# A change to a kernel

A Trainium2 kernel in Tile for eight cores. Each change is traced through the code before it is run; then its result is given, and at the end why.

## The inputs

From the reference program:

~~~python
D_MODEL = 1024
BATCH = 1
SEQ = 512
DEPTH = 2
HEAD_DIM = 64
N_HEADS = D_MODEL // HEAD_DIM
A_GROUPS = ((128, 1), (512, 4), (2048, 16))
A_HEADS_PER_GROUP = N_HEADS // 4
A_HEADS = A_HEADS_PER_GROUP * len(A_GROUPS)
B_HEADS = N_HEADS - A_HEADS
GRID_W = 64
NA_ROWS_MAX = 8
NA_COLS = 16
NA_QCOLS = 16
T5_BUCKETS = 32
T5_MAX_DIST = 1024
CONV_WIDTH = 31
N_EXPERTS = 16
N_GROUPS = 4
TOP_K = 2
D_EXPERT = 512
ALPHA = (2 * DEPTH) ** 0.25
BETA = (8 * DEPTH) ** -0.25
LN_EPS = 1e-5
NEG = -1e30
kernel_name = "hybrid_dilated_natten_conformer_moe_encoder"
_drawn_inputs = setup_float32
def setup_float32(seed: int = 0) -> dict:
    key = jax.random.key(0)
    ks = jax.random.split(key, 24)
    f32 = jnp.float32
    d = D_MODEL
    n_even = (DEPTH + 1) // 2
    n_odd = DEPTH // 2
    def nrm(k, shape, scale):
        return jax.random.normal(k, shape, f32) * scale
    return {
        'x': nrm(ks[0], (BATCH, SEQ, d), 1.0),
        'w_in_attn': nrm(ks[1], (n_even, d, 3 * d), d ** -0.5),
        'w_out_attn': nrm(ks[2], (n_even, d, d), d ** -0.5 * BETA),
        'rel_bias': nrm(ks[3], (T5_BUCKETS, A_HEADS), 0.2),
        'rpb_2d': nrm(ks[4], (n_even, B_HEADS, 2 * NA_ROWS_MAX - 1, 2 * NA_COLS - 1), 0.2),
        'w_pw1': nrm(ks[5], (n_odd, d, 2 * d), d ** -0.5),
        'b_pw1': nrm(ks[6], (n_odd, 2 * d), 0.02),
        'w_dw': nrm(ks[7], (n_odd, CONV_WIDTH, d), CONV_WIDTH ** -0.5),
        'b_dw': nrm(ks[8], (n_odd, d), 0.02),
        'conv_ln_g': 1.0 + nrm(ks[9], (n_odd, d), 0.05),
        'conv_ln_b': nrm(ks[10], (n_odd, d), 0.02),
        'w_pw2': nrm(ks[11], (n_odd, d, d), d ** -0.5 * BETA),
        'b_pw2': nrm(ks[12], (n_odd, d), 0.02),
        'ln_mix_g': 1.0 + nrm(ks[13], (DEPTH, d), 0.05),
        'ln_mix_b': nrm(ks[14], (DEPTH, d), 0.02),
        'ln_ffn_g': 1.0 + nrm(ks[15], (DEPTH, d), 0.05),
        'ln_ffn_b': nrm(ks[16], (DEPTH, d), 0.02),
        'w_router': nrm(ks[17], (d, N_EXPERTS), d ** -0.5),
        'router_bias': nrm(ks[18], (N_EXPERTS,), 0.01),
        'w_gate': nrm(ks[19], (DEPTH, N_EXPERTS, d, D_EXPERT), d ** -0.5),
        'w_up': nrm(ks[20], (DEPTH, N_EXPERTS, d, D_EXPERT), d ** -0.5),
        'w_down': nrm(ks[21], (DEPTH, N_EXPERTS, D_EXPERT, d), D_EXPERT ** -0.5 * BETA),
    }
def setup_float32(seed=0):
    import zlib
    import numpy as np
    out = dict(_drawn_inputs(seed))
    spreads = {}
    factors = {'rel_bias': 3.398,
     'rpb_2d': 3.16,
     'b_pw1': 8.0,
     'b_dw': 3.338,
     'conv_ln_b': 3.807,
     'b_pw2': 3.007,
     'conv_ln_g': 2.758}
    for name, (base, spread) in spreads.items():
        noise = np.random.default_rng([zlib.crc32(name.encode()), seed]).standard_normal(out[name].shape)
        drawn = base * np.exp(spread * noise) if base else spread * noise
        out[name] = __import__('jax').numpy.asarray(drawn.astype(out[name].dtype))
    for name, factor in factors.items():
        out[name] = (out[name] * factor).astype(out[name].dtype)
    return out
def setup_inputs():
    return {k: jnp.asarray(v).astype(jnp.bfloat16) for k, v in setup_float32(0).items()}
~~~

## The kernel

This version passes the check below.

~~~python
import math
from contextlib import ExitStack
import ml_dtypes
import numpy as np
import concourse.bass as bass
from concourse import mybir
BF = mybir.dt.bfloat16
F32 = mybir.dt.float32
U32 = mybir.dt.uint32
I32 = mybir.dt.int32
E_ = mybir.EngineType
ENGINES = (E_.PE, E_.DVE, E_.Activation)
A = mybir.AluOpType
F = mybir.ActivationFunctionType
AX = mybir.AxisListType
GROUP = [list(range(8))]
S, D, H = 512, 1024, 512
ALPHA = 4 ** 0.25
EPS = 1e-5
NEG = -1e30
CAP = 128
TAPS = 31
def input_shard_spec():
    e = ("core_a", "core_b", "hbm")
    return {
        "w_gate": (None, e, None, None),
        "w_up": (None, e, None, None),
        "w_down": (None, e, None, None),
        "w_dw": (None, None, e),
        "b_dw": (None, e),
    }
def _bucket_onehot():
    rel = np.arange(1024) - 511
    n = np.abs(rel)
    nf = np.maximum(n, 1).astype(np.float32)
    large = 8 + (np.log(nf / np.float32(8)) / np.float32(math.log(1024 / 8)) * np.float32(8)).astype(np.int32)
    large = np.minimum(large, 15)
    b = np.where(rel > 0, 16, 0) + np.where(n < 8, n, large)
    return (np.arange(32)[:, None] == b[None, :]).astype(np.float32)
def _masks():
    d = np.arange(896)[None, :] + np.arange(128)[:, None] - 511
    out = []
    for dil in (1, 4, 16):
        out.append((d % dil == 0) & (np.abs(d) <= 64 * dil))
    w0 = np.clip((127 - np.arange(128)) % 64 - 8, 0, 48)[:, None]
    k = np.arange(896)[None, :] % 64
    out.append((k >= w0) & (k < w0 + 16))
    return np.where(np.stack(out), 0.0, NEG)
def kernel(tc, ins, outs):
    with tc.manual_schedule():
        with ExitStack() as es:
            _kernel(tc, ins, outs, es)
def _kernel(tc, ins, outs, es):
    nc = tc.nc
    bf16 = ml_dtypes.bfloat16
    PE, DV, AC, PL = nc.tensor, nc.vector, nc.scalar, nc.gpsimd
    idx = np.arange(128)
    eye = np.eye(128, dtype=np.float32)
    anti = eye[::-1]
    ahi = float(np.float32(ALPHA).astype(bf16))
    alo = float(np.float32(ALPHA - ahi).astype(bf16))
    dup = (idx[None, :] % 64 == np.arange(128)[:, None]).astype(np.float32)
    tri = (np.arange(128)[:, None] < (idx[None, :] % 64)).astype(np.float32) - 1024.0 * dup
    iota = np.tile(np.arange(CAP, dtype=np.float32)[None, :], (128, 1))
    cb_np = np.concatenate([eye, anti, ahi * eye, alo * eye, tri, np.ones((128, 128), np.float32), iota], 1)
    cb_d = nc.inline_tensor(cb_np.astype(bf16), name="c_bf")
    pairm = 0.5 * ((idx[:, None] % 64) == (idx[None, :] % 64)).astype(np.float32)
    cf_np = np.concatenate([pairm, eye, np.ones((128, 128)), np.full((128, 16), -0.5), np.tile([[0.0, EPS, 0.0, 0.0]], (128, 4)),
                            pairm * np.where(idx < 64, 1.0, -1.0)[:, None]], 1).astype(np.float32)
    cf_d = nc.inline_tensor(np.ascontiguousarray(cf_np), name="c_f32")
    onehot_d = nc.inline_tensor(_bucket_onehot().astype(bf16), name="c_onehot")
    masks_d = nc.inline_tensor(_masks().astype(bf16), name="c_masks")
    pid = nc.sync.partition_id()
    vpid = nc.vector.partition_id()
    snap = nc.sync.snap
    wp = es.enter_context(tc.sbuf_pool(name="wp", bufs=1))
    sp = es.enter_context(tc.sbuf_pool(name="sp", bufs=1))
    ap2 = es.enter_context(tc.sbuf_pool(name="ap2", bufs=3))
    dp = es.enter_context(tc.tile_pool(name="dp", bufs=1, space=bass.MemoryType.DRAM))
    pp = es.enter_context(tc.psum_pool(name="pp", bufs=8))
    dma = nc.sync.dma_start
    def ps(name, dt=F32):
        return pp.tile([128, 512] if dt == F32 else [128, 1024], dt, name=name, tag="b")
    def after(ins_, *on):
        for o in on:
            tc.add_manual_dep(ins_.ins, o.ins.name, mybir.DependencyInfo(mybir.DependencyClass.Sync, mybir.DependencyReason.DATA), reason="load order")
    class Exchange:
        def __init__(self, *bufs):
            self.cm = tc.collective(replica_groups=GROUP, shared_outs=list(bufs), sems=len(bufs))
            self.cc = self.cm.__enter__()
            self.bufs, self.n = bufs, 0
        def send(self, in_ap, out_ap=None, **kw):
            sem, full = self.cc.sems[self.n], self.bufs[self.n]
            self.n += 1
            inc = self.cc.remote_dma_broadcast_einops(full if out_ap is None else out_ap, in_ap, remote_sem=sem, **kw)
            self.cc.wait_inc(sem, inc, acquire=[full])
            if self.n == len(self.bufs):
                self.cm.__exit__(None, None, None)
    def T(shape, name, dt=F32, tag=None):
        return sp.tile(shape, dt, name=name, **({"tag": tag} if tag else {}))
    x = ins["x"]
    cb = wp.tile([128, 768 + CAP], BF, name="cb")
    cf = wp.tile([128, 544], F32, name="cf")
    ident, anti_, ahi_, alo_, trim, ones = (cb[:, i * 128:i * 128 + 128] for i in range(6))
    iota_ = cb[:, 768:768 + CAP]
    pairm_, eyef, onef, nhalf, epsf = cf[:, 0:128], cf[:, 128:256], cf[:, 256:384], cf[:, 384:400], cf[:, 400:416]
    difm_ = cf[:, 416:544]
    relb = wp.tile([32, 16], BF, name="relb")
    warm_in = wp.tile([128, 512], BF, name="warm_in")
    DV.memset(warm_in[:], 0.0)
    DV.memset(relb[:], 0.0)
    def warm(n):
        p = ps(f"warm{len(warmed)}")
        warmed.append(n)
        for _ in range(n):
            PE.matmul(p[:], warm_in[:, 0:128], warm_in[:], start=True, stop=True)
    warmed = []
    oneh = T([32, 1024], "oneh", BF, "xe")
    tv = dp.tile([16, 1024], BF, name="tv")
    dma(tv[12:16, :].rearrange("h (a b) -> (h a) b", b=128), warm_in[0:32, 0:128])
    dma(relb[:, 0:12], ins["rel_bias"][:, :])
    dma(oneh[:], onehot_d[:])
    dma(cb[:], cb_d[:])
    xt_tok = T([128, 4, D], "xt_tok", BF, "xg")
    xv = x[0, :, :].rearrange("(t p) d -> p t d", p=128)
    for t in range(4):
        dma(xt_tok[:, t, :], xv[:, t, :])
    dma(tv[12:16, 48:48 + 960].rearrange("h (i s) -> h i s", s=64)[:, :, 0:31], ins["rpb_2d"][0, :, :, :])
    tvs = T([16, 1024], "tvs", BF, "yd")
    warm(7)
    for i in range(2):
        p = ps(f"tvp{i}")
        PE.matmul(p[0:16, :], relb[:], oneh[:, i * 512:i * 512 + 512], start=True, stop=True)
        DV.tensor_copy(tvs[:, i * 512:i * 512 + 512], p[0:16, :])
    win = wp.tile([128, 8, 3, 128], BF, name="win", tag="win")
    isb = snap((pid + 2) // 8)
    offs = (pid * 128 + isb * 1536, pid * 128 + isb * 1024 + 768, pid * 128 + isb * 512 + 1536)
    wi = ins["w_in_attn"]
    def load_win(n):
        dma(win[:, :, n, :], wi[0, :, bass.ds(snap(offs[n]), 128)].rearrange("(k p) c -> p k c", p=128))
    load_win(2)
    dma(tv[0:12, :], tvs[0:12, :])
    load_win(0)
    load_win(1)
    mask = T([128, 896], "mask", BF, "P")
    dma(mask[:], masks_d[bass.ds(snap(pid // 2), 1), :, :].rearrange("o p k -> (o p) k"))
    bw = T([128, 2, 896], "bw", BF, "ysend")
    for hh in range(2):
        row = tv[bass.ds(snap(pid * 2 + hh), 1), :]
        src = bass.AP(row.tensor, row.offset, [[1, 128], [1, 896]])
        dma(bw[:, hh, :], src)
    dma(cf[:], cf_d[:])
    wdw = wp.tile([32, 128], BF, name="wdw")
    DV.memset(wdw[:], 0.0)
    dma(wdw[0:TAPS, :], ins["w_dw"][0, :, :])
    x_own = sp.tile([128, 512], BF, name="x_own")
    xo = x[0, :, :].rearrange("(t s a) (h c) -> s h t a c", t=4, s=8, h=2)
    for h in range(2):
        dma(x_own[h * 64:h * 64 + 64, :], xo[bass.ds(pid, 1), h, :, :, :].rearrange("o t a c -> (o t) a c"))
    wout = wp.tile([128, 8, D], BF, name="wout", tag="w16")
    wov = ins["w_out_attn"][0, :, :].rearrange("(k p) d -> p k d", p=128)
    for i in range(4):
        dma(wout[:, 2 * i:2 * i + 2, :], wov[:, 2 * i:2 * i + 2, :])
    def bc_half(ap1d, name, tag=None):
        t = wp.tile([128, 512], BF, name=name, tag=tag or name)
        for h in range(2):
            dma(t[h * 64:h * 64 + 64, :], ap1d[:, h * 512:h * 512 + 512].broadcast_to([64, 512]))
        return t
    lng, lnb = [None] * 4, [None] * 4
    def load_ln(i):
        key = "ln_ffn" if i % 2 else "ln_mix"
        lng[i] = bc_half(ins[key + "_g"][i // 2:i // 2 + 1, :], f"lg{i}", f"lg{i % 2}")
        lnb[i] = bc_half(ins[key + "_b"][i // 2:i // 2 + 1, :], f"lb{i}", f"lb{i % 2}")
    load_ln(0)
    wr = wp.tile([128, 8, 16], BF, name="wr")
    dma(wr[:], ins["w_router"][:, :].rearrange("(k p) e -> p k e", p=128))
    lcol = wp.tile([128, 2, 2, 8], BF, name="lcol")
    for l in range(2):
        for i, key in enumerate(("ln_mix_g", "ln_mix_b")):
            dma(lcol[:, l, i, :], ins[key][l, :].rearrange("(r c) -> c r", c=128))
    rbias = wp.tile([64, 16], BF, name="rbias")
    dma(rbias[:], ins["router_bias"][:].rearrange("(o e) -> o e", o=1).broadcast_to([64, 16]))
    W = {}
    def moe_tile(l, key):
        kk, n = (4, 1024) if key == "w_down" else (8, 512)
        W[key, l] = wp.tile([128, 2, kk, n], BF, name=f"{key}{l}", tag=f"{key}{l}")
    def load_moe(l, key, e, part, gate=()):
        t = W[key, l]
        kk = t.shape[2] // 2
        ks = slice(part * kk, part * kk + kk)
        d_ = dma(t[:, e, ks, :], ins[key][l, e, :, :].rearrange("(k p) n -> p k n", p=128)[:, ks, :])
        after(d_, *gate)
    for key in ("w_gate", "w_up", "w_down"):
        moe_tile(0, key)
    xT = wp.tile([128, 8, S], BF, name="xT", tag="w_down1")
    vx = sp.tile([128, 4, 2, 65], BF, name="vx")
    DV.memset(vx[:], 1.0)
    def trans_x(t):
        p = ps(f"xTp{t}", BF)
        for k in range(8):
            PE.transpose(p[:, k * 128:k * 128 + 128], xt_tok[:, t, k * 128:k * 128 + 128], ident)
        (DV.tensor_copy if t % 2 else AC.copy)(xT[:, :, t * 128:t * 128 + 128], p[:].rearrange("p (k c) -> p k c", k=8))
    def vproj(t):
        p = ps(f"v{t}")
        for k in range(8):
            PE.matmul(p[:, 0:128], xT[:, k, t * 128:t * 128 + 128], win[:, k, 2, :], start=(k == 0), stop=(k == 7))
        DV.tensor_copy(vx[:, t, :, 0:64], p[:, 0:128].rearrange("p (h c) -> p h c", h=2))
    for t in range(4):
        trans_x(t)
    for t in range(4):
        vproj(t)
    for c0, c1 in ((384, 896), (0, 384)):
        DV.tensor_tensor(bw[:, :, c0:c1], bw[:, :, c0:c1], mask[:, c0:c1].unsqueeze(1).broadcast_to([128, 2, c1 - c0]), op=A.add)
    qT = sp.tile([128, S], BF, name="qT")
    kT = sp.tile([128, S], BF, name="kT")
    for n, dst in ((0, qT), (1, kT)):
        p = ps(f"qk{n}")
        for k in range(8):
            PE.matmul(p[:], win[:, k, n, :], xT[:, k, :], start=(k == 0), stop=(k == 7))
        if n == 0:
            AC.mul(dst[:], p[:], 0.125)
        else:
            AC.copy(dst[:], p[:])
    warm(3)
    pw = ps("pwt", BF)
    PE.transpose(pw[:, 0:32], wdw[:], ident[0:32, 0:32])
    wdt = sp.tile([128, 32], BF, name="wdt")
    DV.tensor_copy(wdt[:], pw[:, 0:32])
    diag = wp.tile([128, TAPS, 128], BF, name="diag")
    for k in range(0, TAPS, 4):
        n = min(4, TAPS - k)
        PL.tensor_tensor(diag[:, k:k + n, :], ident.unsqueeze(1).broadcast_to([128, n, 128]),
                         wdt[:, k:k + n].unsqueeze(2).broadcast_to([128, n, 128]), op=A.mult)
    osend = sp.tile([128, 4, 136], BF, name="osend")
    orecv = T([64, 8, 136], "orecv", BF)
    ex = Exchange(orecv[:].bitcast(U32))
    prs, poss = {}, {}
    last_exp = {}
    def att_s(i):
        t, hh = divmod(i, 2)
        st = osend[:, t, 128:136].bitcast(F32)
        p = ps(f"s{i}")
        hs = slice(hh * 64, hh * 64 + 64)
        PE.matmul(p[:], anti_, bw[:, hh, 384 - 128 * t:896 - 128 * t], start=True, stop=False)
        PE.matmul(p[:], qT[hs, t * 128:t * 128 + 128], kT[hs, :], start=False, stop=True)
        nm = st[:, 2 + hh:3 + hh]
        DV.tensor_reduce(nm, p[:], axis=AX.X, op=A.max, negate=True)
        pr = ap2.tile([128, 512], BF, name="pr")
        last_exp[i] = AC.activation(pr[:], p[:], F.Exp, bias=nm, scale=1.0)
        prs[i] = pr
    def att_t(i):
        pT = ps(f"pT{i}", BF)
        for kt in range(4):
            PE.transpose(pT[:, kt * 128:kt * 128 + 128], prs[i][:, kt * 128:kt * 128 + 128], ident)
        pts = ap2.tile([128, 4, 128], BF, name="pts")
        (DV.tensor_copy if i % 2 else AC.copy)(pts[:], pT[:, 0:512].rearrange("p (k q) -> p k q", k=4))
        prs[i] = pts
    def att_o(i):
        t, hh = divmod(i, 2)
        if hh == 0:
            poss[t] = ps(f"o{t}")
        po = poss[t]
        for kt in range(4):
            PE.matmul(po[:, hh * 65:hh * 65 + 65], prs[i][:, kt, :], vx[:, kt, hh, :], start=(kt == 0), stop=(kt == 3))
        if hh == 1:
            pv = po[:, 0:130].rearrange("p (h c) -> p h c", h=2)
            DV.tensor_copy(osend[:, t, 0:128].rearrange("p (h c) -> p h c", h=2), pv[:, :, 0:64])
            DV.tensor_copy(osend[:, t, 128:136].bitcast(F32)[:, 0:2], pv[:, :, 64])
    for i in range(8 + 3):
        if i < 8:
            att_s(i)
        if 0 <= i - 2 < 8:
            att_t(i - 2)
        if i - 3 >= 0:
            att_o(i - 3)
    ex.send(osend[:].bitcast(U32), rearrange="R (S a) t f -> S (t a) R f", sizes={"a": 16})
    wrg = wp.tile([128, 2, 8, 16], F32, name="wrg")
    rsum = wp.tile([64, 2, 2, 16], F32, name="rsum")
    prs_ = ps("rsump")
    warm(8)
    for l in range(2):
        PL.tensor_tensor(wrg[:, l], wr[:], lcol[:, l, 0, :].unsqueeze(2).broadcast_to([128, 8, 16]), op=A.mult)
        for i in range(2):
            c0 = (2 * l + i) * 16
            for k in range(8):
                PE.matmul(prs_[0:64, c0:c0 + 16], lcol[:, l, i, k:k + 1].broadcast_to([128, 64]), wr[:, k, :], start=(k == 0), stop=(k == 7))
    AC.copy(rsum[:].rearrange("p l i e -> p (l i e)"), prs_[0:64, 0:64])
    for l in range(2):
        DV.tensor_scalar(rsum[:, l, 0, :], rsum[:, l, 0, :], -1.0, None, op0=A.mult)
    stt = orecv[:, :, 128:136].bitcast(F32)
    nmv = stt[:, 0:6, 2:4].rearrange("p (g r) h -> p g r h", g=3)
    sv = stt[:, 0:6, 0:2].rearrange("p (g r) h -> p g r h", g=3)
    mn = sp.tile([64, 2, 2], F32, name="mn")
    wt = sp.tile([64, 16], F32, name="wt")
    ee = sp.tile([64, 3, 2, 2], F32, name="ee")
    comb0 = DV.tensor_tensor(mn[:], nmv[:, 0], nmv[:, 1], op=A.min)
    DV.reciprocal(wt[:, 12:16].rearrange("p (r h) -> p r h", r=2), stt[:, 6:8, 0:2])
    DV.tensor_tensor(mn[:], mn[:], nmv[:, 2], op=A.min)
    for g in range(3):
        DV.tensor_tensor(ee[:, g], mn[:], nmv[:, g], op=A.subtract)
    AC.activation(ee[:], ee[:], F.Exp)
    es_ = sp.tile([64, 3, 2, 2], F32, name="es_")
    DV.tensor_tensor(es_[:], ee[:], sv, op=A.mult)
    den = sp.tile([64, 2, 2], F32, name="den")
    DV.tensor_reduce(den[:].rearrange("p r h -> p (r h)"), es_[:].rearrange("p g r h -> p (r h) g"), axis=AX.X, op=A.add)
    DV.reciprocal(den[:], den[:])
    DV.tensor_tensor(wt[:, 0:12].rearrange("p (g r) -> p g r", g=3), ee[:].rearrange("p g r h -> p g (r h)"),
                     den[:].rearrange("p r h -> p (r h)").unsqueeze(1).broadcast_to([64, 3, 4]), op=A.mult)
    oc = T([64, 16, 64], "oc", BF, "PT")
    ov = orecv[:, :, 0:128].rearrange("p r (h c) -> p r h c", h=2)
    wv_ = wt[:].rearrange("p (r h) -> p r h", h=2)
    oT = sp.tile([128, 8, 64], BF, name="oT")
    pT = ps("oTp", BF)
    mproj = [ps(f"mproj{q}")[:, 0:256] for q in range(2)]
    for q in range(2):
        PE.matmul(mproj[q], ahi_, x_own[:, q * 256:q * 256 + 256], start=True, stop=False)
        PE.matmul(mproj[q], alo_, x_own[:, q * 256:q * 256 + 256], start=False, stop=False)
    warm(6)
    for i in range(2):
        rs = slice(4 * i, 4 * i + 4)
        DV.tensor_tensor(oc[:, 8 * i:8 * i + 8, :].rearrange("p (r h) c -> p r h c", h=2), ov[:, rs],
                         wv_[:, rs].unsqueeze(3).broadcast_to([64, 4, 2, 64]), op=A.mult)
        for r in range(4 * i, 4 * i + 4):
            PE.transpose(pT[:, r * 64:r * 64 + 64], oc[:, 2 * r:2 * r + 2, :].rearrange("p h c -> p (h c)"), ident[0:64, 0:64])
        AC.copy(oT[:, rs, :], pT[:, 256 * i:256 * i + 256].rearrange("p (r c) -> p r c", r=4))
    def col_pair(out_t, lhs, rhs, q, stop):
        for h in range(2):
            c0 = h * 512 + q * 256
            PE.matmul(out_t[h * 64:h * 64 + 64, :], lhs, rhs[:, c0:c0 + 256], start=False, stop=stop)
    for q in range(2):
        for r in range(8):
            col_pair(mproj[q], oT[:, r, :], wout[:, r, :], q, r == 7)
    for key in ("w_gate", "w_up"):
        for part in range(2):
            load_moe(0, key, 0, part, (comb0,))
    for key in ("w_gate", "w_up"):
        for part in range(2):
            load_moe(0, key, 1, part, (comb0,))
    load_ln(1)
    def ln_stats(y, i):
        st = T([128, 2, 6], f"bs{i}")
        for q in range(2):
            DV.bn_stats(st[:, q, :], y[q])
        mv = T([128, 2], f"mv{i}")
        DV.bn_aggr(mv[:], st[:].rearrange("p j s -> p (j s)"))
        return mv
    def ln_eps(i):
        p = ps(f"lnp{i}")
        PE.matmul(p[:, 0:3], pairm_, epsf[:, 0:3], start=True, stop=False)
        return p
    def ln_rstd(p, mv, i):
        PE.matmul(p[:, 0:2], pairm_, mv[:], start=False, stop=False)
        PE.matmul(p[:, 2:3], difm_, mv[:, 0:1], start=False, stop=True)
        ve = T([128, 2], f"ve{i}")
        rstd = T([128, 1], f"rstd{i}")
        DV.tensor_copy(ve[:], p[:, 1:3])
        DV.scalar_tensor_tensor(ve[:, 0:1], ve[:, 1:2], ve[:, 1:2], ve[:, 0:1], op0=A.mult, op1=A.add)
        PL.tensor_tensor(rstd[:], ve[:, 0:1], nhalf[:, 0:1], op=A.pow)
        mean = T([128, 1], f"mean{i}")
        DV.tensor_copy(mean[:], p[:, 0:1])
        return mean, rstd
    def ln_center(y, mean, i):
        z = T([128, 512], f"z{i}", F32, "lz")
        for q in range(2):
            c = slice(q * 256, q * 256 + 256)
            DV.scalar_tensor_tensor(z[:, c], y[q], mean[:], lng[i][:, c], op0=A.subtract, op1=A.mult)
        return z
    def ln_out(out, z, rstd, i):
        return DV.scalar_tensor_tensor(out, z[:], rstd[:], lnb[i][:], op0=A.mult, op1=A.add)
    def norm_route(y, i, l, hi, lo, gates, exg):
        yc = T([128, 512], f"yc{l}", F32, "f2")
        for q in range(2):
            AC.copy(yc[:, q * 256:q * 256 + 256], y[q])
        mv = ln_stats(y, i)
        pl = ln_eps(i)
        p = ps(f"ycT{l}")
        for j in range(4):
            PE.transpose(p[:, j * 128:j * 128 + 128], yc[:, j * 128:j * 128 + 128], eyef)
        ycT = T([128, 4, 2, 64], f"ycT{l}", F32, "xf")
        for q in range(2):
            AC.copy(ycT[:, 2 * q:2 * q + 2], p[:, q * 256:q * 256 + 256].rearrange("p (j h c) -> p j h c", j=2, h=2))
        mean, rstd = ln_rstd(pl, mv, i)
        lg = ps(f"lgt{l}")
        for j in range(4):
            for h in range(2):
                PE.matmul(lg[0:64, 0:16], ycT[:, j, h, :], wrg[:, l, h * 4 + j, :], start=(j == 0 and h == 0), stop=(j == 3 and h == 1))
        warm(9)
        z = ln_center(y, mean, i)
        tl = T([64, 16], f"tl{l}")
        DV.scalar_tensor_tensor(tl[:], rsum[:, l, 0, :], mean[0:64, :], lg[0:64, 0:16], op0=A.mult, op1=A.add)
        DV.scalar_tensor_tensor(tl[:], tl[:], rstd[0:64, :], rsum[:, l, 1, :], op0=A.mult, op1=A.add)
        ex_ = T([64, 16], f"ex{l}")
        AC.activation(ex_[:], tl[:], F.Exp, scale=-1.0)
        last = ln_out(hi[:], z, rstd, i)
        exg.send(hi[:], repeat="R p f -> S p R f")
        sc = T([64, 16], f"sc{l}")
        DV.tensor_scalar(sc[:], ex_[:], 1.0, None, op0=A.add)
        DV.reciprocal(sc[:], sc[:])
        sel = T([64, 16], f"sel{l}")
        DV.tensor_tensor(sel[:], sc[:], rbias[:], op=A.add)
        s4 = sel[:].rearrange("p (g a b) -> p g a b", g=4, a=2)
        pr6 = T([64, 4, 6], f"pr6{l}")
        DV.tensor_tensor(pr6[:, :, 0:4].rearrange("p g (b c) -> p g b c", b=2), s4[:, :, 0, :].unsqueeze(3).broadcast_to([64, 4, 2, 2]),
                         s4[:, :, 1, :].unsqueeze(2).broadcast_to([64, 4, 2, 2]), op=A.add)
        DV.tensor_tensor(pr6[:, :, 4:6], s4[:, :, :, 0], s4[:, :, :, 1], op=A.add)
        grp = T([64, 4], f"grp{l}")
        gm = T([64, 1], f"gm{l}")
        DV.tensor_reduce(gm[:], pr6[:], axis=AX.XY, op=A.max)
        DV.tensor_reduce(grp[:], pr6[:], axis=AX.X, op=A.max)
        pen = T([64, 4], f"pen{l}")
        DV.tensor_scalar(pen[:], grp[:], gm[:], -1e30, op0=A.is_lt, op1=A.mult)
        v = T([64, 16], f"v_{l}")
        DV.tensor_tensor(v[:].rearrange("p (g a) -> p g a", g=4), sel[:].rearrange("p (g a) -> p g a", g=4),
                         pen[:].unsqueeze(2).broadcast_to([64, 4, 4]), op=A.add)
        m8 = T([64, 8], f"m8{l}")
        DV.max(m8[:], v[:])
        DV.scalar_tensor_tensor(gates[:, 0:16], v[:], m8[:, 1:2], sc[:], op0=A.is_ge, op1=A.mult, accum_out=gates[:, 16:17])
        exg.send(gates[:], repeat="R p f -> S p R f")
        xf = T([128, 512], f"xf{l}", F32, "xf")
        ln_out(xf[:], z, rstd, i)
        DV.tensor_tensor(lo[:], xf[:], hi[:], op=A.subtract)
        return last
    def residual(p, hi, lo):
        PE.matmul(p, ahi_, hi, start=True, stop=False)
        PE.matmul(p, alo_, hi, start=False, stop=False)
        PE.matmul(p, ahi_, lo, start=False, stop=False)
    def spill(l, count, posf, g2, xg, ysend, base=CAP):
        with tc.If(count > base, name=f"spill{l}_{base}"):
            u = f"{l}_{base}"
            DV.tensor_scalar(posf[:], posf[:], 1024.0 - base if base == CAP else -float(CAP), None, op0=A.add)
            P = T([128, 8, 2, CAP], f"P{u}", BF, "P")
            for r in range(8):
                DV.tensor_tensor(P[:, r], iota_.unsqueeze(1).broadcast_to([128, 2, CAP]),
                                 posf[:, r].unsqueeze(2).broadcast_to([128, 2, CAP]), op=A.is_equal)
            xe = T([128, 2, 4, 2, CAP], f"xe{u}", BF, "xe")
            for j in range(4):
                for h in range(2):
                    pa = ps(f"ga{u}{j}{h}")
                    hs = slice(h * 64, h * 64 + 64)
                    for r in range(8):
                        PE.matmul(pa[:, 0:2 * CAP], xg[hs, r, j * 128:j * 128 + 128],
                                  P[hs, r, :, :].rearrange("p e c -> p (e c)"), start=(r == 0), stop=(r == 7))
                    AC.copy(xe[:, h, j, :, :], pa[:, 0:2 * CAP].rearrange("p (e c) -> p e c", e=2))
            pgs = ps(f"pgs{u}")
            for e in range(2):
                for r in range(8):
                    PE.matmul(pgs[0:CAP, e:e + 1], P[0:64, r, e, :], g2[:, r, e:e + 1], start=(r == 0), stop=(r == 7))
            gs = T([128, 2], f"gs{u}")
            DV.tensor_copy(gs[0:CAP, :], pgs[0:CAP, 0:2])
            PT = T([128, 2, 8, 64], f"PT{u}", BF, "PT")
            yd = T([128, 2, D], f"yd{u}", BF, "yd")
            for e in range(2):
                ppt = ps(f"ppt{u}{e}", BF)
                for r in range(8):
                    PE.transpose(ppt[0:CAP, r * 64:r * 64 + 64], P[0:64, r, e, :], ident[0:64, 0:64])
                AC.copy(PT[0:CAP, e, :, :], ppt[0:CAP, 0:512].rearrange("p (r c) -> p r c", r=8))
                hid = gate_up(l, e, xe, u)
                down(l, e, hid, gs, yd, u)
            for q in range(2):
                for r in range(0, 8, 2):
                    dst = ysend[:, q, r:r + 2, :]
                    DV.tensor_tensor(dst, scatter(PT, yd, q, r, u), dst, op=A.add)
            if base + CAP < S:
                spill(l, count, posf, g2, xg, ysend, base + CAP)
    def gate_up(l, e, xe, u):
        n = 4 * CAP
        pg, pu = ps(f"pg{u}{e}"), ps(f"pu{u}{e}")
        for dst, w in ((pg, W["w_gate", l]), (pu, W["w_up", l])):
            for m in range(4):
                for k in range(8):
                    PE.matmul(dst[:, m * CAP:m * CAP + CAP], w[:, e, k, m * 128:m * 128 + 128],
                              xe[:, k // 4, k % 4, e, :], start=(k == 0), stop=(k == 7))
        th = T([128, n], f"th{u}{e}", F32, "f2")
        AC.activation(th[:], pg[:, 0:n], F.Tanh, scale=0.5)
        DV.scalar_tensor_tensor(th[:], th[:], 1.0, pg[:, 0:n], op0=A.add, op1=A.mult)
        hid = T([128, 4, CAP], f"hid{u}{e}", BF, f"hid{e}")
        DV.tensor_tensor(hid[:], th[:].rearrange("p (m c) -> p m c", m=4), pu[:, 0:n].rearrange("p (m c) -> p m c", m=4), op=A.mult)
        return hid
    def down(l, e, hid, gs, yd, u):
        for half in range(2):
            py = ps(f"py{u}{e}{half}")
            for m in range(4):
                PE.matmul(py[0:CAP, :], hid[:, m, :], W["w_down", l][:, e, m, half * 512:half * 512 + 512], start=(m == 0), stop=(m == 3))
            dst = yd[0:CAP, e, half * 512:half * 512 + 512]
            if half:
                DV.tensor_scalar(dst, py[0:CAP, :], gs[0:CAP, e:e + 1], None, op0=A.mult)
            else:
                AC.activation(dst, py[0:CAP, :], F.Copy, scale=gs[0:CAP, e:e + 1])
    def scatter(PT, yd, q, r, u):
        py = ps(f"ys{u}{q}{r}")
        for rr in range(2):
            for e in range(2):
                for h in range(2):
                    PE.matmul(py[h * 64:h * 64 + 64, rr * 256:rr * 256 + 256], PT[0:CAP, e, r + rr, :],
                              yd[0:CAP, e, h * 512 + q * 256:h * 512 + q * 256 + 256], start=(e == 0), stop=(e == 1))
        return py[:].rearrange("p (r c) -> p r c", r=2)
    def moe(hi, lo, l, xg, gall, hooks):
        yr = [T([128, 8, 256], f"yr{l}{q}", BF, f"yr{q}") for q in range(2)]
        exy = Exchange(yr[0][:], yr[1][:])
        g2 = T([64, 8, 2], f"g2{l}", BF)
        mk = T([64, 8, 2], f"mk{l}", BF)
        gsel = gall[:, :, bass.ds(vpid * 2, 2)]
        got = DV.tensor_scalar(mk[:], gsel, 0.0, None, op0=A.is_gt)
        hooks["routed"](got)
        pos = ps(f"pos{l}")
        PE.matmul(pos[:, 0:16], trim[0:64, :], mk[:].rearrange("p r e -> p (r e)"), start=True, stop=False)
        for r in range(7):
            n = 7 - r
            PE.matmul(pos[:, 2 * r + 2:16].rearrange("p (r e) -> p r e", e=2), ones[0:64, :], mk[:, r:r + 1, :].broadcast_to([64, n, 2]),
                      start=False, stop=(r == 6))
        wsr = T([64, 8], f"wsr{l}")
        DV.reciprocal(wsr[:], gall[:, :, 16])
        DV.scalar_tensor_tensor(g2[:], gsel, 0.5, wsr[:].unsqueeze(2).broadcast_to([64, 8, 2]), op0=A.mult, op1=A.mult)
        posb = T([128, 8, 2], f"posb{l}", BF)
        DV.tensor_scalar(posb[:], pos[:, 0:16].rearrange("p (r e) -> p r e", e=2), 1024.0, None, op0=A.add)
        pcnt = ps(f"cnt{l}")
        for r in range(8):
            PE.matmul(pcnt[0:1, 0:2], ones[0:64, 0:1], mk[:, r, :], start=(r == 0), stop=(r == 7))
        P = T([128, 8, 2, CAP], f"P{l}", BF, "P")
        for r in range(0, 8, 2):
            DV.tensor_tensor(P[:, r:r + 2].rearrange("p r e c -> p (r e) c"), iota_.unsqueeze(1).broadcast_to([128, 4, CAP]),
                             posb[:, r:r + 2].rearrange("p r e -> p (r e)").unsqueeze(2).broadcast_to([128, 4, CAP]), op=A.is_equal)
        posf = T([128, 8, 2], f"posf{l}")
        DV.tensor_copy(posf[:], pos[:, 0:16].rearrange("p (r e) -> p r e", e=2))
        most = T([1, 1], f"most{l}", I32)
        DV.tensor_reduce(most[:], pcnt[0:1, 0:2], axis=AX.X, op=A.max)
        count = nc.values_load(most[0:1, 0:1], engines=ENGINES, min_val=0, max_val=S)
        xe = T([128, 2, 4, 2, CAP], f"xe{l}", BF, "xe")
        for j in range(4):
            pa = [ps(f"ga{l}{j}{h}") for h in range(2)]
            for r in range(8):
                for h in range(2):
                    hs = slice(h * 64, h * 64 + 64)
                    PE.matmul(pa[h][:, 0:2 * CAP], xg[hs, r, j * 128:j * 128 + 128],
                              P[hs, r, :, :].rearrange("p e c -> p (e c)"), start=(r == 0), stop=(r == 7))
            for h in range(2):
                (DV.tensor_copy if h else AC.copy)(xe[:, h, j, :, :], pa[h][:, 0:2 * CAP].rearrange("p (e c) -> p e c", e=2))
        hid = [gate_up(l, 0, xe, l)]
        pgs = ps(f"pgs{l}")
        for e in range(2):
            for r in range(8):
                PE.matmul(pgs[0:CAP, e:e + 1], P[0:64, r, e, :], g2[:, r, e:e + 1], start=(r == 0), stop=(r == 7))
        gs = T([128, 2], f"gs{l}")
        DV.tensor_copy(gs[0:CAP, :], pgs[0:CAP, 0:2])
        PT = T([128, 2, 8, 64], f"PT{l}", BF, "PT")
        ppt = ps(f"ppt{l}", BF)
        for e in range(2):
            for r in range(8):
                PE.transpose(ppt[0:CAP, e * 512 + r * 64:e * 512 + r * 64 + 64], P[0:64, r, e, :], ident[0:64, 0:64])
            AC.copy(PT[0:CAP, e, :, :], ppt[0:CAP, e * 512:e * 512 + 512].rearrange("p (r c) -> p r c", r=8))
        hid.append(gate_up(l, 1, xe, l))
        hooks["ffn"]()
        yd = T([128, 2, D], f"yd{l}", BF, "yd")
        for e in range(2):
            down(l, e, hid[e], gs, yd, l)
        ysend = T([128, 2, 8, 256], f"ysend{l}", BF, "ysend")
        for q in range(2):
            for r in range(0, 8, 2):
                (DV.tensor_copy if (r // 2) % 2 else AC.copy)(ysend[:, q, r:r + 2, :], scatter(PT, yd, q, r, l))
        spill(l, count, posf, g2, xg, ysend)
        for q in range(2):
            exy.send(ysend[:, q], rearrange="R p S f -> S p R f")
        y = [ps(f"yacc{l}{q}")[:, 0:256] for q in range(2)]
        for q in range(2):
            c = slice(q * 256, q * 256 + 256)
            residual(y[q], hi[:, c], lo[:, c])
        warm(7)
        for q in range(2):
            for r in range(8):
                PE.matmul(y[q], ident, yr[q][:, r, :], start=False, stop=(r == 7))
        return y
    hi1 = sp.tile([128, 512], BF, name="hi1", tag="hi")
    lo1 = sp.tile([128, 512], BF, name="lo1", tag="lo")
    xg = T([128, 8, 512], "xg0", BF, "xg")
    gall = T([64, 8, 17], "gall0")
    gates = T([64, 17], "gates0")
    exg = Exchange(xg[:], gall[:])
    norm_route(mproj, 0, 0, hi1, lo1, gates, exg)
    wpw1 = wp.tile([128, 8, 2, 128], BF, name="wpw1", tag="win")
    bpw1 = wp.tile([128, 2], BF, name="bpw1")
    bdw = wp.tile([128, 1], BF, name="bdw")
    cgb = wp.tile([128, 2, 8], BF, name="cgb")
    late = {}
    def load_conv():
        for n in range(2):
            o = snap(pid * 128 + n * 1024)
            dma(wpw1[:, :, n, :], ins["w_pw1"][0, :, bass.ds(o, 128)].rearrange("(k p) c -> p k c", p=128))
            dma(bpw1[:, n:n + 1], ins["b_pw1"][0, bass.ds(o, 128)].rearrange("(c o) -> c o", o=1))
        dma(bdw[:], ins["b_dw"][0, :].rearrange("(c o) -> c o", o=1))
        dma(cgb[:, 0, :], ins["conv_ln_g"][0, :].rearrange("(r c) -> c r", c=128))
        dma(cgb[:, 1, :], ins["conv_ln_b"][0, :].rearrange("(r c) -> c r", c=128))
        late["bpw2"] = bc_half(ins["b_pw2"][0:1, :], "bpw2")
    def load_pw2():
        t = wp.tile([128, 8, D], BF, name="wpw2", tag="w16")
        v = ins["w_pw2"][0, :, :].rearrange("(k p) d -> p k d", p=128)
        for i in range(4):
            dma(t[:, 2 * i:2 * i + 2, :], v[:, 2 * i:2 * i + 2, :])
        late["wpw2"] = t
    def routed0(got):
        for e in range(2):
            for part in range(2):
                load_moe(0, "w_down", e, part, (got,))
        load_conv()
        load_pw2()
        for key in ("w_gate", "w_up", "w_down"):
            moe_tile(1, key)
        for key in ("w_gate", "w_up"):
            for e in range(2):
                for part in range(2):
                    load_moe(1, key, e, part)
    nop = lambda *a: None
    p = moe(hi1, lo1, 0, xg, gall, {"routed": routed0, "ffn": nop})
    hi2 = sp.tile([128, 512], BF, name="hi2", tag="hi2")
    xf2 = sp.tile([128, 512], F32, name="xf2", tag="xf")
    cx = T([128, 8, 512], "cx", BF, "xg")
    exc = Exchange(cx[:])
    mv = ln_stats(p, 1)
    pl = ln_eps(1)
    mean, rstd = ln_rstd(pl, mv, 1)
    warm(5)
    z = ln_center(p, mean, 1)
    ln_out(hi2[:], z, rstd, 1)
    ln_out(xf2[:], z, rstd, 1)
    pT2 = ps("x2Tp", BF)
    for j in range(4):
        PE.transpose(pT2[:, j * 128:j * 128 + 128], hi2[:, j * 128:j * 128 + 128], ident)
    x2T = T([128, 512], "x2T", BF, "kT")
    AC.copy(x2T[:], pT2[:, 0:512])
    exc.send(x2T[:], repeat="R p f -> S p R f")
    warm(9)
    lo2 = sp.tile([128, 512], BF, name="lo2", tag="lo")
    DV.tensor_tensor(lo2[:], xf2[:], hi2[:], op=A.subtract)
    DV.tensor_scalar(cgb[:], cgb[:], 0.5, None, op0=A.mult)
    bp = T([128, 3], "bp")
    DV.tensor_copy(bp[:, 0:1], bpw1[:, 0:1])
    DV.tensor_scalar(bp[:, 1:2], bpw1[:, 1:2], 0.5, None, op0=A.mult)
    DV.tensor_copy(bp[:, 2:3], bdw[:])
    up = T([128, 544], "up", BF, "osend")
    DV.memset(up[:], 0.0)
    cr = T([128, 8, 64], "cr", BF, "vx")
    load_ln(2)
    load_ln(3)
    exr = Exchange(cr[:])
    cxv = cx[:].rearrange("p r (j h t a) -> p j h t r a", j=4, h=2, t=4)
    pc = [ps("pca"), ps("pcg")]
    for n in (1, 0):
        for j in range(4):
            for h in range(2):
                first = PE.matmul(pc[n][:], wpw1[:, h * 4 + j, n, :], cxv[:, j, h], start=(j == 0 and h == 0), stop=(j == 3 and h == 1))
    for e in range(2):
        for part in range(2):
            load_moe(1, "w_down", e, part, (first,))
    sg = T([128, 512], "sg", F32, "f2")
    AC.activation(sg[:], pc[1][:], F.Tanh, scale=0.5, bias=bp[:, 1:2])
    DV.tensor_scalar(sg[:], sg[:], 0.5, 0.5, op0=A.mult, op1=A.add)
    DV.scalar_tensor_tensor(up[:, 15:527], pc[0][:], bp[:, 0:1], sg[:], op0=A.add, op1=A.mult)
    pcv = ps("pcv")
    for k in range(TAPS):
        PE.matmul(pcv[:], diag[:, k, :], up[:, k:k + 512], start=(k == 0), stop=(k == TAPS - 1))
    warm(6)
    cs = T([128, 8, 64], "cs", BF, "qT")
    AC.activation(cs[:].rearrange("p s (t a) -> p t s a", t=4), pcv[:].rearrange("p (t s a) -> p t s a", t=4, s=8), F.Identity, bias=bp[:, 2:3])
    exr.send(cs[:], rearrange="R c S p -> S c R p")
    sq = T([128, 8, 64], "sq", F32, "lz")
    xcg = T([128, 8, 64], "xcg", F32, "f2")
    cv = T([128, 8, 64], "cv", BF, "sq")
    th = T([128, 8, 64], "cth", F32, "yr0")
    for i in range(2):
        AC.activation(sq[:, 4 * i:4 * i + 4], cr[:, 4 * i:4 * i + 4], F.Square)
    pm = ps("pmean")
    pmr = ps("pmeanr")
    for r in range(8):
        PE.matmul(pm[0:64, 0:1], cr[:, r, :], ones[:, 0:1], start=(r == 0), stop=(r == 7))
    for r in range(8):
        PE.matmul(pmr[:, 0:64], ones, cr[:, r, :], start=(r == 0), stop=(r == 7))
    pv = ps("pvar")
    for r in range(8):
        PE.matmul(pv[0:64, 0:1], sq[:, r, :], onef[:, 0:1], start=(r == 0), stop=(r == 7))
    warm(3)
    ms = T([64, 4], "ms")
    mean = T([128, 64], "cmean")
    DV.tensor_scalar(ms[:, 0:1], pm[0:64, 0:1], -1.0 / 1024, None, op0=A.mult)
    DV.tensor_scalar(mean[:], pmr[:, 0:64], -1.0 / 1024, None, op0=A.mult)
    DV.tensor_scalar(ms[:, 1:2], ms[:, 0:1], ms[:, 0:1], -1.0, op0=A.mult, op1=A.mult)
    for i in range(2):
        q = slice(4 * i, 4 * i + 4)
        DV.tensor_tensor(xcg[:, q], cr[:, q], mean[:].unsqueeze(1).broadcast_to([128, 4, 64]), op=A.add)
    DV.tensor_scalar(ms[:, 1:2], ms[:, 1:2], EPS, None, op0=A.add)
    DV.scalar_tensor_tensor(ms[:, 2:3], pv[0:64, 0:1], 1.0 / 1024, ms[:, 1:2], op0=A.mult, op1=A.add)
    PL.tensor_tensor(ms[:, 3:4], ms[:, 2:3], nhalf[0:64, 0:1], op=A.pow)
    DV.tensor_tensor(xcg[:], xcg[:], cgb[:, 0, :].unsqueeze(2).broadcast_to([128, 8, 64]), op=A.mult)
    dg = T([64, 64], "dg")
    DV.tensor_scalar(dg[:], eyef[0:64, 0:64], ms[:, 3:4], None, op0=A.mult)
    pR = ps("pR")
    PE.matmul(pR[:, 0:64], onef[0:64, :], dg[:], start=True, stop=True)
    for i in range(2):
        q = slice(4 * i, 4 * i + 4)
        DV.tensor_tensor(xcg[:, q], xcg[:, q], pR[:, 0:64].unsqueeze(1).broadcast_to([128, 4, 64]), op=A.mult)
        DV.tensor_tensor(xcg[:, q], xcg[:, q], cgb[:, 1, q].unsqueeze(2).broadcast_to([128, 4, 64]), op=A.add)
        AC.activation(th[:, q], xcg[:, q], F.Tanh)
    for i in range(2):
        q = slice(4 * i, 4 * i + 4)
        DV.scalar_tensor_tensor(cv[:, q], th[:, q], 1.0, xcg[:, q], op0=A.add, op1=A.mult)
    pc2 = [ps(f"pc2{q}")[:, 0:256] for q in range(2)]
    for q in range(2):
        c = slice(q * 256, q * 256 + 256)
        residual(pc2[q], hi2[:, c], lo2[:, c])
        PE.matmul(pc2[q], ident, late["bpw2"][:, c], start=False, stop=False)
    for rr in range(2):
        for q in range(2):
            for r in range(4 * rr, 4 * rr + 4):
                col_pair(pc2[q], cv[:, r, :], late["wpw2"][:, r, :], q, r == 7)
    hi3 = sp.tile([128, 512], BF, name="hi3", tag="hi")
    lo3 = sp.tile([128, 512], BF, name="lo3", tag="lo")
    xg3 = T([128, 8, 512], "xg1", BF, "xg")
    gall3 = T([64, 8, 17], "gall1")
    gates3 = T([64, 17], "gates1")
    exg3 = Exchange(xg3[:], gall3[:])
    norm_route(pc2, 2, 1, hi3, lo3, gates3, exg3)
    p = moe(hi3, lo3, 1, xg3, gall3, {"routed": nop, "ffn": nop})
    x4 = sp.tile([128, 512], BF, name="x4", tag="hi2")
    xo4 = T([128, 8, 512], "xo4", BF, "xg")
    exo = Exchange(xo4[:])
    mv = ln_stats(p, 3)
    pl = ln_eps(3)
    mean, rstd = ln_rstd(pl, mv, 3)
    z = ln_center(p, mean, 3)
    ln_out(x4[:], z, rstd, 3)
    exo.send(x4[:], repeat="R p f -> S p R f")
    od = outs[0][0, :, :].rearrange("(t r a) (h c) -> h t a r c", t=4, r=8, h=2)
    for h in range(2):
        for t in range(4):
            (nc.sync if t % 2 else nc.scalar).dma_start(od[h, t], xo4[h * 64 + t * 16:h * 64 + t * 16 + 16, :, :])
~~~

## The check

Each version is built for the chip and then run in the instruction-level simulator with its race detector on. The run must end, and the outputs must be finite and agree with the reference within bounds. A version can fail by a data race, a semaphore race, a deadlock, NaN or inf, wrong values, a read of memory that it has not written, or a refusal by the build. The simulator fills memory that was never written with NaN and refuses most reads of bytes that still belong to an earlier tile. Tile gives a tile its slot at its first write; tiles of one tag take their slots in the order in which the code first writes them, while other ready work may be reordered; a deadlock over slots is found when the kernel is built.

## Change 1, to the kernel above

~~~diff
--- before.py
+++ after.py
@@ -20,6 +20,7 @@
 NEG = -1e30
 CAP = 128
 TAPS = 31
+SIDE_BANKS = ("warm", "tvp", "pwt", "rsump", "lnp", "pos", "cnt", "pgs", "pmean", "pR", "pvar", "lgt")
 def input_shard_spec():
     e = ("core_a", "core_b", "hbm")
     return {
@@ -77,10 +78,15 @@
     sp = es.enter_context(tc.sbuf_pool(name="sp", bufs=1))
     ap2 = es.enter_context(tc.sbuf_pool(name="ap2", bufs=3))
     dp = es.enter_context(tc.tile_pool(name="dp", bufs=1, space=bass.MemoryType.DRAM))
-    pp = es.enter_context(tc.psum_pool(name="pp", bufs=8))
+    pp = es.enter_context(tc.psum_pool(name="pp", bufs=6))
+    pq = es.enter_context(tc.psum_pool(name="pq", bufs=2))
     dma = nc.sync.dma_start
+    spilling = []
     def ps(name, dt=F32):
-        return pp.tile([128, 512] if dt == F32 else [128, 1024], dt, name=name, tag="b")
+        shape = [128, 512] if dt == F32 else [128, 1024]
+        if spilling or name.startswith(SIDE_BANKS):
+            return pq.tile(shape, dt, name=name, tag="s")
+        return pp.tile(shape, dt, name=name, tag="b")
     def after(ins_, *on):
         for o in on:
             tc.add_manual_dep(ins_.ins, o.ins.name, mybir.DependencyInfo(mybir.DependencyClass.Sync, mybir.DependencyReason.DATA), reason="load order")
@@ -117,21 +123,19 @@
     warmed = []
     oneh = T([32, 1024], "oneh", BF, "xe")
     tv = dp.tile([16, 1024], BF, name="tv")
-    dma(tv[12:16, :].rearrange("h (a b) -> (h a) b", b=128), warm_in[0:32, 0:128])
+    xt_tok = T([128, 4, D], "xt_tok", BF, "xg")
+    xv = x[0, :, :].rearrange("(t p) d -> p t d", p=128)
+    dma(xt_tok[:, 0, :], xv[:, 0, :])
+    dma(cb[:, 0:128], cb_d[:, 0:128])
+    dma(xt_tok[:, 1, :], xv[:, 1, :])
     dma(relb[:, 0:12], ins["rel_bias"][:, :])
     dma(oneh[:], onehot_d[:])
-    dma(cb[:], cb_d[:])
-    xt_tok = T([128, 4, D], "xt_tok", BF, "xg")
-    xv = x[0, :, :].rearrange("(t p) d -> p t d", p=128)
-    for t in range(4):
+    for t in range(2, 4):
         dma(xt_tok[:, t, :], xv[:, t, :])
+    dma(tv[12:16, :].rearrange("h (a b) -> (h a) b", b=128), warm_in[0:32, 0:128])
+    dma(cb[:, 128:], cb_d[:, 128:])
     dma(tv[12:16, 48:48 + 960].rearrange("h (i s) -> h i s", s=64)[:, :, 0:31], ins["rpb_2d"][0, :, :, :])
     tvs = T([16, 1024], "tvs", BF, "yd")
-    warm(7)
-    for i in range(2):
-        p = ps(f"tvp{i}")
-        PE.matmul(p[0:16, :], relb[:], oneh[:, i * 512:i * 512 + 512], start=True, stop=True)
-        DV.tensor_copy(tvs[:, i * 512:i * 512 + 512], p[0:16, :])
     win = wp.tile([128, 8, 3, 128], BF, name="win", tag="win")
     isb = snap((pid + 2) // 8)
     offs = (pid * 128 + isb * 1536, pid * 128 + isb * 1024 + 768, pid * 128 + isb * 512 + 1536)
@@ -139,8 +143,25 @@
     def load_win(n):
         dma(win[:, :, n, :], wi[0, :, bass.ds(snap(offs[n]), 128)].rearrange("(k p) c -> p k c", p=128))
     load_win(2)
+    load_win(0)
+    xT = wp.tile([128, 8, S], BF, name="xT", tag="w_down1")
+    vx = sp.tile([128, 4, 2, 65], BF, name="vx")
+    DV.memset(vx[:], 1.0)
+    def trans_x(t):
+        p = ps(f"xTp{t}", BF)
+        for k in range(8):
+            PE.transpose(p[:, k * 128:k * 128 + 128], xt_tok[:, t, k * 128:k * 128 + 128], ident)
+        (DV.tensor_copy if t % 2 else AC.copy)(xT[:, :, t * 128:t * 128 + 128], p[:].rearrange("p (k c) -> p k c", k=8))
+    warm(4)
+    trans_x(0)
+    trans_x(1)
+    for i in range(2):
+        p = ps(f"tvp{i}")
+        PE.matmul(p[0:16, :], relb[:], oneh[:, i * 512:i * 512 + 512], start=True, stop=True)
+        DV.tensor_copy(tvs[:, i * 512:i * 512 + 512], p[0:16, :])
     dma(tv[0:12, :], tvs[0:12, :])
-    load_win(0)
+    trans_x(2)
+    trans_x(3)
     load_win(1)
     mask = T([128, 896], "mask", BF, "P")
     dma(mask[:], masks_d[bass.ds(snap(pid // 2), 1), :, :].rearrange("o p k -> (o p) k"))
@@ -192,21 +213,13 @@
         after(d_, *gate)
     for key in ("w_gate", "w_up", "w_down"):
         moe_tile(0, key)
-    xT = wp.tile([128, 8, S], BF, name="xT", tag="w_down1")
-    vx = sp.tile([128, 4, 2, 65], BF, name="vx")
-    DV.memset(vx[:], 1.0)
-    def trans_x(t):
-        p = ps(f"xTp{t}", BF)
-        for k in range(8):
-            PE.transpose(p[:, k * 128:k * 128 + 128], xt_tok[:, t, k * 128:k * 128 + 128], ident)
-        (DV.tensor_copy if t % 2 else AC.copy)(xT[:, :, t * 128:t * 128 + 128], p[:].rearrange("p (k c) -> p k c", k=8))
+    for part in range(2):
+        load_moe(0, "w_gate", 0, part)
     def vproj(t):
         p = ps(f"v{t}")
         for k in range(8):
             PE.matmul(p[:, 0:128], xT[:, k, t * 128:t * 128 + 128], win[:, k, 2, :], start=(k == 0), stop=(k == 7))
         DV.tensor_copy(vx[:, t, :, 0:64], p[:, 0:128].rearrange("p (h c) -> p h c", h=2))
-    for t in range(4):
-        trans_x(t)
     for t in range(4):
         vproj(t)
     for c0, c1 in ((384, 896), (0, 384)):
@@ -284,9 +297,6 @@
             c0 = (2 * l + i) * 16
             for k in range(8):
                 PE.matmul(prs_[0:64, c0:c0 + 16], lcol[:, l, i, k:k + 1].broadcast_to([128, 64]), wr[:, k, :], start=(k == 0), stop=(k == 7))
-    AC.copy(rsum[:].rearrange("p l i e -> p (l i e)"), prs_[0:64, 0:64])
-    for l in range(2):
-        DV.tensor_scalar(rsum[:, l, 0, :], rsum[:, l, 0, :], -1.0, None, op0=A.mult)
     stt = orecv[:, :, 128:136].bitcast(F32)
     nmv = stt[:, 0:6, 2:4].rearrange("p (g r) h -> p g r h", g=3)
     sv = stt[:, 0:6, 0:2].rearrange("p (g r) h -> p g r h", g=3)
@@ -323,6 +333,9 @@
         for r in range(4 * i, 4 * i + 4):
             PE.transpose(pT[:, r * 64:r * 64 + 64], oc[:, 2 * r:2 * r + 2, :].rearrange("p h c -> p (h c)"), ident[0:64, 0:64])
         AC.copy(oT[:, rs, :], pT[:, 256 * i:256 * i + 256].rearrange("p (r c) -> p r c", r=4))
+    AC.copy(rsum[:].rearrange("p l i e -> p (l i e)"), prs_[0:64, 0:64])
+    for l in range(2):
+        DV.tensor_scalar(rsum[:, l, 0, :], rsum[:, l, 0, :], -1.0, None, op0=A.mult)
     def col_pair(out_t, lhs, rhs, q, stop):
         for h in range(2):
             c0 = h * 512 + q * 256
@@ -330,13 +343,9 @@
     for q in range(2):
         for r in range(8):
             col_pair(mproj[q], oT[:, r, :], wout[:, r, :], q, r == 7)
-    for key in ("w_gate", "w_up"):
+    for key, e in (("w_up", 0), ("w_gate", 1)):
         for part in range(2):
-            load_moe(0, key, 0, part, (comb0,))
-    for key in ("w_gate", "w_up"):
-        for part in range(2):
-            load_moe(0, key, 1, part, (comb0,))
-    load_ln(1)
+            load_moe(0, key, e, part, (comb0,))
     def ln_stats(y, i):
         st = T([128, 2, 6], f"bs{i}")
         for q in range(2):
@@ -427,6 +436,7 @@
     def spill(l, count, posf, g2, xg, ysend, base=CAP):
         with tc.If(count > base, name=f"spill{l}_{base}"):
             u = f"{l}_{base}"
+            spilling.append(base)
             DV.tensor_scalar(posf[:], posf[:], 1024.0 - base if base == CAP else -float(CAP), None, op0=A.add)
             P = T([128, 8, 2, CAP], f"P{u}", BF, "P")
             for r in range(8):
@@ -460,6 +470,7 @@
                 for r in range(0, 8, 2):
                     dst = ysend[:, q, r:r + 2, :]
                     DV.tensor_tensor(dst, scatter(PT, yd, q, r, u), dst, op=A.add)
+            spilling.pop()
             if base + CAP < S:
                 spill(l, count, posf, g2, xg, ysend, base + CAP)
     def gate_up(l, e, xe, u):
@@ -524,7 +535,6 @@
         DV.tensor_copy(posf[:], pos[:, 0:16].rearrange("p (r e) -> p r e", e=2))
         most = T([1, 1], f"most{l}", I32)
         DV.tensor_reduce(most[:], pcnt[0:1, 0:2], axis=AX.X, op=A.max)
-        count = nc.values_load(most[0:1, 0:1], engines=ENGINES, min_val=0, max_val=S)
         xe = T([128, 2, 4, 2, CAP], f"xe{l}", BF, "xe")
         for j in range(4):
             pa = [ps(f"ga{l}{j}{h}") for h in range(2)]
@@ -557,14 +567,15 @@
         for q in range(2):
             for r in range(0, 8, 2):
                 (DV.tensor_copy if (r // 2) % 2 else AC.copy)(ysend[:, q, r:r + 2, :], scatter(PT, yd, q, r, l))
-        spill(l, count, posf, g2, xg, ysend)
-        for q in range(2):
-            exy.send(ysend[:, q], rearrange="R p S f -> S p R f")
+        count = nc.values_load(most[0:1, 0:1], engines=ENGINES, min_val=0, max_val=S)
         y = [ps(f"yacc{l}{q}")[:, 0:256] for q in range(2)]
         for q in range(2):
             c = slice(q * 256, q * 256 + 256)
             residual(y[q], hi[:, c], lo[:, c])
-        warm(7)
+        warm(6)
+        spill(l, count, posf, g2, xg, ysend)
+        for q in range(2):
+            exy.send(ysend[:, q], rearrange="R p S f -> S p R f")
         for q in range(2):
             for r in range(8):
                 PE.matmul(y[q], ident, yr[q][:, r, :], start=False, stop=(r == 7))
@@ -597,9 +608,12 @@
             dma(t[:, 2 * i:2 * i + 2, :], v[:, 2 * i:2 * i + 2, :])
         late["wpw2"] = t
     def routed0(got):
+        for part in range(2):
+            load_moe(0, "w_up", 1, part, (got,))
         for e in range(2):
             for part in range(2):
-                load_moe(0, "w_down", e, part, (got,))
+                load_moe(0, "w_down", e, part)
+        load_ln(1)
         load_conv()
         load_pw2()
         for key in ("w_gate", "w_up", "w_down"):
~~~

### Trace

1. Diff hunks in order.
   - `SIDE_BANKS` is a new tuple of name prefixes.
   - PSUM pools become `pp` (6 slots, tag "b") and `pq` (2 slots, tag "s"); `ps` routes by prefix or by a non-empty `spilling`.
   - Opening loads are reordered; `cb` loads as columns 0:128 and 128:.
   - `trans_x`, `xT` (tag "w_down1") and `vx` move up, `tvp` goes between `trans_x(1)` and `trans_x(2)`, and `warm(7)` becomes `warm(4)`.
   - `w_gate` expert 0 loads early without a gate; `w_up` expert 1 and `load_ln(1)` move to `routed0`; `w_down` loses its gate.
   - The `rsum` copy and negation move after the `oT` copies.
   - `spill` pushes and pops `spilling`.
   - In `moe`, `values_load`, the `yacc` residuals and a warm of 6 now stand before `spill`.

2. PSUM space. A `ps` tile is 512 × 4 = 2048 bytes or 1024 × 2 = 2048 bytes, one bank. 6 + 2 = 8 banks, which is all that the Trainium skill's PSUM page gives a partition. The pools fit.

3. Which names go to `pq`? By prefix: `warm*`, `tvp0/1`, `pwt`, `rsump`, `lnp*`, `lgt*`, `pos*`, `cnt*`, `pgs*`, `pmean`, `pvar`, `pR`. `"pmeanr".startswith("pmean")` is true, so `pmeanr` lands there too. `pg00` does not start with `pgs`; `oTp`, `pca`, `pcv`, `ppt`, `py` stay in `pp`.

4. Opening loads. `trans_x(0)` reads `ident`, which is `cb[:, 0:128]`, and `xt_tok[:, 0, :]`; both DMAs stand before it. `tvp` reads all of `relb` [32, 16]: the memset writes all its columns and the DMA then 0:12. `oneh` is loaded before. `tv[12:16]` still gets zeros before the `rpb_2d` rows, and Tile orders the two writes to the same DRAM tile. `anti_` and the other constants come from `cb[:, 128:]`, issued before their first readers.

5. Can the sync queue stall on itself? `dma(tv[0:12, :], tvs[0:12, :])` waits for the two `tvp` copies. On the tensor engine those follow `warm(4)`, `trans_x(0)` and `trans_x(1)`, which need `cb[:, 0:128]` and `xt_tok` 0 and 1. All those loads and `oneh`, `relb` were issued ahead on the queue. No cycle. `pq` there: `warm0`, `tvp0`, then `tvp1` after `warm0` is released.

6. Weights. Expert loads of layer 0: `w_gate` 0 early, `w_up` 0 and `w_gate` 1 on `comb0`, `w_up` 1 in `routed0`, `w_down` both in `routed0`. Each (key, expert, part) appears once, before `gate_up` in the code. `lng[1]`, `lnb[1]` are set in `routed0`, called inside the first `moe`; the first reader is `ln_center(p, 1 …)` after it, and `norm_route` at layer 0 uses index 0. `load_ln(3)`, of the same tag, is later. `xT` is first written before the layer-1 `w_down` tile that shares its tag, as the tag requires.

7. `rsump` now lives longer: does `warm(6)` block on it? The code has `prs_ = ps("rsump")` and then `warm(8)`, so the first writes are the `warm(8)` bank, then `rsump`. `warm(6)` needs a third tile while `rsump` is unread; the `warm(8)` bank has only its own matmuls as accessors and is free. So `warm(6)` takes that, whether slots rotate or come from a free list. The `oT` transposes follow, then `AC.copy(rsum…)` reads `rsump`; `lnp0` comes after that. Readers of `rsum` are in `norm_route`, later. The order holds.

8. `norm_route`: `lnp0`, `lgt0`, `warm(9)`. The warm bank needs `lnp0` released, and its last reader, `DV.tensor_copy(mean[:], p[:, 0:1])`, stands earlier and does not wait for `lgt`. `pos0` then needs a bank: the warm's or `lgt0`, read by `tl`. `cnt0` next, then `pgs0` after `posb`/`posf` read `pos0` or after `most` reads `cnt0`. No circular wait.

9. `pp` with six banks. Attention holds at once an `s`, a `pT` and an `o`, each freed by its copy. `norm_route` holds `mproj` ×2, possibly `oTp`, and `ycT`: four. In `moe`, `ga` pairs, `pg`/`pu`, `ppt`, `py`, `ys` are freed promptly. `yacc` takes two, then `x2Tp`, `pca`, `pcg`: five at most. `pc2` two. Six suffice.

10. Spill with `yacc` open. Within the branch `spilling` is non-empty, so every tile is from `pq`: `ga` singly, `pgs` freed by the `gs` copy, `ppt` freed by its copy to `PT`, `pg` and `pu` together (two banks, exactly the pool), then `py`, `ys` singly. `hid` frees `pg` and `pu` before `down`. The `pop` precedes the nested `spill`, which pushes its own base; three nested levels behave alike. Live `pq` tiles at entry: `pos`, `cnt` and `pgs` are already read and the warm bank has no reader. The skill says `first_mm` clears only the bank written, so starts in `pq` banks leave the two `yacc` banks' bits, and their sums resume with `start=False`.

11. Moved `values_load`: `most` is written by the reduce earlier and has a name-derived tag of its own; the load now follows the main scatter. `count` is used only in `spill`. `residual` reads `hi` and `lo`, written in `norm_route`. `ysend` goes out after `spill`, as its last write demands.

12. The convolution norm holds three `pq` tiles: `pmean`, `pmeanr`, `pvar`, in two banks. `pvar`'s first matmul needs a bank, and in code its releaser stands later: `DV.tensor_scalar(ms[:, 0:1], pm[0:64, 0:1] …)`. Is that a cycle? That vector instruction reads only `pm`, whose matmuls precede `pvar` on the tensor engine, and nothing ahead of it on the vector engine reads `pvar`. Tile lets other ready work go ahead, so it issues, frees `pmean`, and `pvar` starts. `warm(3)` then needs `pmeanr`, freed by the next vector operation, `mean`. `pR` follows the warm or `pvar`'s read. It is a wait but not a cycle, provided the scheduler continues with other engines; the behaviour of `tc.manual_schedule` is not printed.

13. Weighing. No race, unwritten read or illegal operand was found: `pq` has the same access paths as `pp`. The riskiest point is `pvar`, the third live tile in a two-bank pool; `DV.tensor_scalar(ms[:, 0:1], pm[0:64, 0:1] …)`, which depends on `pm` alone, closes it. If that failed, it would appear as a slot deadlock at build. The forecast is a pass, with deadlock as the main residual.

Verdict before the run: it passes the check (chance of passing: 73 in 100).

### Result

The version passed the check.

## Why change 1 passed

A near version deadlocked:

~~~text
concourse.bass_interp.DeadlockException: Deadlock detected!
Tile ga0_12800_1171 (needed by I-1159, BassTileConditionalBlock from kernel.py::431) is waiting for a slot of tag 'b' of pool 'pp' (bufs=8); only 2 of that tag's slots are held (by yacc00_1144, yacc01_1145), but this control-flow block can't start until as many are free as its body uses.
Tile lg3_2383 (needed by I-2384, InstDMACopy from kernel.py::182) is waiting for a slot of tag 'lg1' of pool 'wp' (bufs=1); all of that tag's slots are held by lg1_700.
If the tiles on a line above must be live at the same time, raise bufs= for their tag or give some of them another tag.
[cut]
~~~

From that version to this one:

~~~diff
--- before.py
+++ after.py
@@ -21,4 +21,5 @@
 CAP = 128
 TAPS = 31
+SIDE_BANKS = ("warm", "tvp", "pwt", "rsump", "lnp", "pos", "cnt", "pgs", "pmean", "pR", "pvar", "lgt")
 def input_shard_spec():
     e = ("core_a", "core_b", "hbm")
@@ -78,8 +79,13 @@
     ap2 = es.enter_context(tc.sbuf_pool(name="ap2", bufs=3))
     dp = es.enter_context(tc.tile_pool(name="dp", bufs=1, space=bass.MemoryType.DRAM))
-    pp = es.enter_context(tc.psum_pool(name="pp", bufs=8))
+    pp = es.enter_context(tc.psum_pool(name="pp", bufs=6))
+    pq = es.enter_context(tc.psum_pool(name="pq", bufs=2))
     dma = nc.sync.dma_start
+    spilling = []
     def ps(name, dt=F32):
-        return pp.tile([128, 512] if dt == F32 else [128, 1024], dt, name=name, tag="b")
+        shape = [128, 512] if dt == F32 else [128, 1024]
+        if spilling or name.startswith(SIDE_BANKS):
+            return pq.tile(shape, dt, name=name, tag="s")
+        return pp.tile(shape, dt, name=name, tag="b")
     def after(ins_, *on):
         for o in on:
@@ -431,4 +437,5 @@
         with tc.If(count > base, name=f"spill{l}_{base}"):
             u = f"{l}_{base}"
+            spilling.append(base)
             DV.tensor_scalar(posf[:], posf[:], 1024.0 - base if base == CAP else -float(CAP), None, op0=A.add)
             P = T([128, 8, 2, CAP], f"P{u}", BF, "P")
@@ -464,4 +471,5 @@
                     dst = ysend[:, q, r:r + 2, :]
                     DV.tensor_tensor(dst, scatter(PT, yd, q, r, u), dst, op=A.add)
+            spilling.pop()
             if base + CAP < S:
                 spill(l, count, posf, g2, xg, ysend, base + CAP)
~~~

The place most likely to break is `spill(l, count, posf, g2, xg, ysend)`. It now stands after `residual(y[q], hi[:, c], lo[:, c])`, so both `yacc` banks hold unfinished sums across the conditional.

The rule comes from the message: a control-flow block "can't start until as many are free as its body uses". In the near version the slots of tag "b" must be free before the block starts, even if the body could reuse them one after another.

The near version has one PSUM pool, `bufs=8`, tag "b". `yacc00` and `yacc01` hold 2, so 6 are free and the body evidently needs more. The `yacc` banks are released only after the last matmuls and their readers, which follow the block. The wait on `lg3` is a consequence: `lg1` is read by `ln_center(p, 1` after that point.

Here `spilling.append(base)` and `if spilling or name.startswith(SIDE_BANKS)` send every PSUM tile of the body to `pq`, and `spilling.pop()` precedes the nested `spill`, which pushes again. The body asks for nothing of `pp`, where `yacc` sits. In `pq`, `pos`, `cnt` and `pgs` have been read by then, and the bank of `warm(6)` has only matmuls to finish, so both slots come free. The body's largest simultaneous need is `pg` with `pu`, two.

On a chip. No chip run of this version is shown, and a pass in the simulator leaves that open.

The trace in hindsight. The forecast was right. Step 10 decided it: the body draws only on `pq`, and `pos` and `cnt` are already read at entry. It counted tiles live at once and lacked the message's rule that the block waits for its slots as a whole, so it never said that a body on `pp` would block behind `yacc`.

Step 13 misjudges the risk in "The riskiest point is `pvar`": the near version, which lacks the split, deadlocks at the spill conditional with 2 slots held by `yacc`. Step 12 rested on a guess about `tc.manual_schedule`; the pass settles that doubt: `pmean`, `pmeanr` and `pvar` get through two slots. Its deadlock is absent from the passing version. Step 9 is wrong in "each freed by its copy" for the `s` banks, which are freed by the `DV.tensor_reduce` and the `F.Exp` activation that read them; the verdict does not turn on it.

To carry over. When a change moves a Tile conditional between the start and the end of a PSUM accumulation, check, for each tag with slots that stay held across the block, whether its body uses that tag too, because the block waits for its slots before it starts.
